# Splitting the first load of V between the sync queue with a DVE cast and casting Pool DMAs, with small DMAs that place the pieces on chosen DMA engines

A Trainium2 kernel in Tile, reviewed for correctness before it was run.

## The reference

~~~python
import numpy as np
def setup_inputs():
    batch, n_heads, seq, head_dim = 8, 12, 1024, 64
    return {
        "attn_weights": np.random.randn(batch, n_heads, seq, seq).astype(np.float32),
        "v": np.random.randn(batch, n_heads, seq, head_dim).astype(np.float32),
    }
def reference(attn_weights: np.ndarray, v: np.ndarray) -> np.ndarray:
    return np.einsum('bhqs,bhsd->bhqd', attn_weights, v).astype(np.float32)
import numpy as _np_drawn
_drawn = setup_inputs
def setup_inputs():
    _np_drawn.random.seed(5946337)
    return _drawn()
~~~

## The kernel before

This version passed the check below.

~~~python
from contextlib import ExitStack
import concourse.bass as bass
import concourse.tile as tile
from concourse import bass_utils, mybir
from concourse.bass import ds, ts
from concourse._compat import with_exitstack
@with_exitstack
def kernel_body(
    ctx: ExitStack,
    tc: tile.TileContext,
    attn_weights: bass.AP,
    v: bass.AP,
    out: bass.AP,
):
    nc = tc.nc
    fp32 = mybir.dt.float32
    bf16 = mybir.dt.bfloat16
    PE, DVE, ACT = (getattr(mybir.EngineType, x) for x in ("PE", "DVE", "Activation"))
    B, H, Q, S = attn_weights.shape
    D = v.shape[-1]
    NH = B * H
    P = 128
    VH = 4
    VP = P // VH
    G = Q // VP // 2
    GH = G // 2
    HP = P // 2
    KW = S // (2 * P)
    SB = S // P
    VB = S // VP // SB
    NV = NH // VH
    NU = 2 * NV
    HELD_FROM = NV - 8
    BY_SYNC = NV - 4
    LOOPED = HELD_FROM
    NO = 8 + 2
    HALVED = NU - 2
    def slot(q):
        return q % 4 if q < LOOPED + 2 else q - LOOPED + 2
    attn_q = attn_weights.rearrange("b (hq four) (p r) s -> (b hq) (four p) (r s)", four=VH, p=VP)
    out_q = out.rearrange("b (hq four) (p r) d -> (b hq) (four p) (r d)", four=VH, p=VP)
    out_2 = out.rearrange("b h q d -> (b h) q d").rearrange(
        "(hq two four) (p r) d -> hq (four p) two (r d)", two=2, four=VH, p=VP
    )
    v_2 = v.rearrange("b h q d -> (b h) q d").rearrange(
        "(hq two four) (p r) d -> hq (four p) two (r d)", two=2, four=VH, p=VP
    )
    def on_dve(g):
        return g % 8 in (0, 2, 4, 5, 7)
    def count_of(g):
        return sum(on_dve(x) == on_dve(g) for x in range(g + 1))
    PER_DVE = sum(on_dve(g) for g in range(G))
    PER_ACT = G - PER_DVE
    with tc.tile_critical(no_gpsimd_drain=True):
        sem = tc.alloc_semaphore
        sb = lambda name, shape, dt: nc.alloc_sbuf_tensor(name, shape, dt).ap()
        ident = sb("ident", [P, P], fp32)
        spread = sb("spread", [P, VB, P], bf16)
        abf = [sb(f"abf{i}", [P, G, S], bf16) for i in range(2)]
        at = sb("at", [P, G, KW, P, 2], bf16)
        vr = sb("vr", [P, 2, VB, SB * D], bf16)
        vbf = sb("vbf", [P, SB, VH, D], bf16)
        ot = sb("ot", [P, GH, P], fp32)
        osb = sb("osb", [P, NO, 2 * G, D], fp32)
        v32 = osb[:, ds(NO - 2, 2)].rearrange("p n r d -> p (n r d)")
        bank = [nc.alloc_psum_tensor(f"bank{i}", [P, 512], fp32).ap() for i in range(8)]
        pt = [b.rearrange("p (k j) -> p k j", k=KW) for b in bank[:4]]
        po = bank[4:6]
        px = bank[6:8]
        s_abf = [sem(f"s_abf{i}") for i in range(2)]
        s_second = {n: sem(f"s_second{n}") for n in range(HALVED, NU)}
        s_v0, s_v = sem("s_v0"), sem("s_v")
        s_osb = [sem(f"s_osb{i}") for i in range(2)]
        s_held, s_end = sem("s_held"), sem("s_end")
        s_t = {True: sem("s_t_dve"), False: sem("s_t_act")}
        s_sp = [sem("s_sp_dve"), sem("s_sp_act")]
        s_m = [sem("s_m_dve"), sem("s_m_act")]
        s_back = sem("s_back")
        s_cp = [sem(f"s_cp{g}") for g in range(G - 4)]
        s_last = [sem("s_last_dve"), sem("s_last_act")]
        s_ot = [sem(f"s_ot{h}") for h in range(2)]
        s_vbf = [sem(f"s_vbf{h}") for h in range(2)]
        s_out, s_fin = sem("s_out"), [sem("s_fin0"), sem("s_fin1")]
        s_memset, s_const, s_vr = sem("s_memset"), sem("s_const"), sem("s_vr")
        s_half, s_free = sem("s_half"), sem("s_free")
        pe = nc.tensor
        def transpose_g(a, g, n):
            if g >= 4:
                pe.wait_ge(s_cp[g - 4], n)
            words = a[:, g].bitcast(fp32).rearrange("p (c k) -> p k c", k=KW)
            for k in range(KW):
                last = pe.matmul(
                    out=pt[g % 4][:, k],
                    lhsT=words[:, k],
                    rhs=ident,
                    is_transpose=True,
                    start=(k == 0),
                    stop=(k == KW - 1),
                )
            last.then_inc(s_t[on_dve(g)])
        def spread_v(two, banks):
            for h, ps in enumerate(banks):
                rows = ds(h * VP, VP)
                for b in range(VB):
                    last = pe.matmul(
                        out=ps,
                        lhsT=spread[rows, b],
                        rhs=vr[rows, two, b],
                        start=(b == 0),
                        stop=(b == VB - 1),
                    )
                last.then_inc(s_sp[h % 2])
        def transpose_back(parts=((0, 4, px[0]), (4, 4, px[1]))):
            for j0, jn, ps in parts:
                for j in range(jn):
                    last = pe.matmul(
                        out=ps[:, ds(j * P, P)],
                        lhsT=ot[:, j0 + j],
                        rhs=ident,
                        is_transpose=True,
                        start=(j == 0),
                        stop=(j == jn - 1),
                    )
                last.then_inc(s_back)
        def multiply(outs, h, half):
            n = 0
            for kw in range(KW):
                for par in range(2):
                    last = pe.matmul(
                        out=outs,
                        lhsT=vbf[:, 2 * kw + par, h],
                        rhs=at[:, ds(half * GH, GH), kw, ds(h * VP, VP), par],
                        start=(n == 0),
                        stop=(n == SB - 1),
                    )
                    n += 1
            return last
        def wait_both(s, n):
            for x in s:
                pe.wait_ge(x, n)
        def pe_unit(i, n, loaded, it):
            pe.wait_ge(*loaded)
            for g in range(G):
                if g == GH:
                    pe.wait_ge(s_half, n)
                transpose_g(abf[i], g, n)
            wait_both(s_ot, n)
            if i == 0:
                pe.wait_ge(s_vr, it)
                odd = pe.snap((it - 1) % 2)
                with pe.If(odd > 0):
                    spread_v(1, po + px)
                with pe.Else():
                    spread_v(0, po + px)
                wait_both(s_vbf, it * 2)
            transpose_back()
            wait_both(s_last, n)
            for hp in range(2):
                for h in range(2):
                    for half in range(2):
                        outs = po[hp][ds(half * D, D), ds(h * GH * VP, GH * VP)]
                        last = multiply(outs, 2 * hp + h, half)
                last.then_inc(s_m[hp])
        pe.wait_ge(s_const, 1 + VH)
        with nc.Fori(1, NV + 1, 1, engines=(PE,)) as it:
            loaded = pe.snap(it * 16)
            second = pe.snap(it * 2)
            first = pe.snap(second - 1)
            pe_unit(0, first, (s_abf[0], loaded), it)
            pe_unit(1, second, (s_abf[1], loaded), it)
        wait_both(s_ot, NU + 1)
        transpose_back()
        def engine(dve):
            eng = nc.vector if dve else nc.scalar
            copy = nc.vector.tensor_copy if dve else nc.scalar.copy
            per = PER_DVE if dve else PER_ACT
            e = 0 if dve else 1
            def spread_copy(h, ps, count):
                eng.wait_ge(s_sp[e], count)
                copy(
                    out=vbf[:, :, h], in_=ps.rearrange("p (k d) -> p k d", k=SB)
                ).then_inc(s_vbf[e])
            def back_copy(rows, j0, jn, ps, count):
                eng.wait_ge(s_back, count)
                return copy(
                    out=rows.rearrange("p (half j) d -> p j half d", half=2)[:, ds(j0, jn)],
                    in_=ps[:, ds(0, jn * P)].rearrange("p (j half d) -> p j half d", half=2, d=D),
                )
            def rows_of(n):
                return osb[:, slot(n // 2), ds(n % 2 * G, G)]
            def back_copies(rows, count, free=None):
                if free is not None:
                    eng.wait_ge(s_free, free)
                for k in range(2):
                    last = back_copy(rows, 4 * k, 4, px[k], count + k + 1)
                last.then_inc(s_out)
            def copy_g(g, count):
                eng.wait_ge(s_t[dve], count)
                ins = copy(
                    out=at[:, g].rearrange("c k j two -> c (k j two)"),
                    in_=bank[g % 4].bitcast(bf16),
                )
                if g < G - 4:
                    ins.then_inc(s_cp[g])
                elif g == (G - 1 if dve else G - 2):
                    ins.then_inc(s_last[e])
            def product(count):
                eng.wait_ge(s_m[e], count)
                copy(
                    out=ot.rearrange("c j (h p) -> c h j p", h=VH)[:, ds(2 * e, 2)],
                    in_=po[e].rearrange("c (h j p) -> c h j p", h=2, j=GH),
                ).then_inc(s_ot[e])
            mine = [g for g in range(G) if on_dve(g) == dve]
            def unit(n, base, rows, free):
                of_t, of_sp, of_back, of_m = base
                for g in mine:
                    copy_g(g, of_t + (n * per + count_of(g)))
                if n % 2 == 0:
                    spread_copy(e, po[e], of_sp + (n + 1))
                    spread_copy(2 + e, px[e], of_sp + (n + 2))
                if not dve:
                    back_copies(rows, of_back + 2 * n, free)
                product(of_m + (n + 1))
            un, iters = (2, NV) if dve else (8, LOOPED // 4)
            with nc.Fori(1, iters + 1, 1, engines=(DVE if dve else ACT,)) as it:
                base = [eng.snap(it * (un * k) - un * k) for k in (per, 1, 2, 1)]
                of_free = None if dve else eng.snap(it * 2 - 1)
                for n in range(un):
                    rows = osb[:, (n - 1) // 2 % 4, ds((n - 1) % 2 * G, G)]
                    free = of_free + n // 4 if n in (1, 5) and not dve else None
                    unit(n, base, rows, free)
            for n in range(un * iters, NU):
                free = LOOPED // 2 + 1 if n == un * iters + 1 else None
                unit(n, (0, 0, 0, 0), rows_of(n - 1), free)
            k = 1 - e
            back_copy(rows_of(NU - 1), 4 * k, 4, px[k], 2 * NU + k + 1).then_inc(s_fin[k])
        nc.vector.memset(ident, 0.0).then_inc(s_memset)
        nc.vector.memset(spread, 0.0).then_inc(s_memset)
        for h in range(2):
            nc.vector.memset(ot[:, :, ds(h * HP, HP)], 0.0).then_inc(s_ot[h])
        nc.vector.wait_ge(s_v0, 16)
        nc.vector.tensor_copy(out=vr.rearrange("p two b x -> p (two b x)"), in_=v32).then_inc(s_vr, 2)
        engine(True)
        engine(False)
        pool = nc.gpsimd
        def load_attn(n):
            pieces = [(0, G)] if n < HALVED else [(0, GH), (GH, GH)]
            for g0, gn in pieces:
                pool.dma_start(
                    out=abf[n % 2][:, ds(g0, gn)].rearrange("p g s -> p (g s)"),
                    in_=attn_q[n // 2][:, ds((n % 2 * G + g0) * S, gn * S)],
                ).then_inc(s_abf[n % 2] if g0 == 0 else s_second[n], 16)
        def load_v(iv):
            pool.dma_start(
                out=vr.rearrange("p two b x -> p two (b x)"), in_=v_2[iv]
            ).then_inc(s_v, 16)
        def store(q, fours, eng, done):
            eng.wait_ge(s_out, 2 * (q + fours) + 1)
            at_slot = osb[:, ds(slot(q), fours)].rearrange("p n r d -> p n (r d)")
            eng.dma_start(
                out=out_2[q // 2] if fours == 2 else out_q[q],
                in_=at_slot if fours == 2 else at_slot[:, 0],
                **({"single_packet": True} if eng is pool else {}),
            ).then_inc(done, 16)
        def store_2(q):
            store(q, 2, pool, s_osb[q // 2 % 2] if q < HELD_FROM else s_held)
        load_attn(0)
        load_attn(1)
        pool.wait_ge(s_memset, 2)
        pool.affine_select(
            out=ident,
            in_=ident,
            compare_op=mybir.AluOpType.not_equal,
            fill=1.0,
            base=0,
            pattern=[[-1, P]],
            channel_multiplier=1,
        ).then_inc(s_const)
        for h in range(VH):
            pool.wait_ge(s_const, h + 1)
            pool.affine_select(
                out=spread[ds(h * VP, VP)],
                in_=spread[ds(h * VP, VP)],
                compare_op=mybir.AluOpType.not_equal,
                fill=1.0,
                base=0,
                pattern=[[1, VB], [-1, P]],
                channel_multiplier=VB,
            ).then_inc(s_const)
        for n in range(NU - 2):
            q, i = n // 2, n % 2
            if i == 0 and q % 2 == 1 and q + 1 < NV:
                for s in s_sp:
                    pool.wait_ge(s, 2 * q + 2)
                load_v((q + 1) // 2)
            pool.wait_ge(s_t[True], (n + 1) * PER_DVE)
            load_attn(n + 2)
            if i == 0 and q % 2 == 0 and 0 < q <= HELD_FROM:
                store_2(q - 2)
        for q in range(HELD_FROM, BY_SYNC, 2):
            store_2(q)
        pool.drain()
        nc.sync.dma_start(
            out=v32.rearrange("p (two x) -> p two x", two=2), in_=v_2[0]
        ).then_inc(s_v0, 16)
        nc.sync.sem_inc(s_free, 2)
        for n in range(-2, NU - 2):
            if n + 2 < HALVED:
                nc.sync.wait_ge(s_abf[n % 2], 16 * ((n + 2) // 2 + 1))
            else:
                nc.sync.wait_ge(s_second[n + 2], 16)
            nc.sync.sem_inc(s_half)
            if n >= 0 and n % 2 == 0:
                q = n // 2
                if q % 2 == 1 and q + 1 < NV:
                    nc.sync.wait_ge(s_v, 16 * ((q + 1) // 2))
                    nc.sync.sem_inc(s_vr, 2)
                if q % 2 == 1 and 1 < q <= HELD_FROM:
                    nc.sync.wait_ge(s_osb[(q - 3) // 2 % 2], 16 * ((q - 3) // 4 + 1))
                    nc.sync.sem_inc(s_free)
        store(NV - 4, 2, nc.sync, s_end)
        store(NV - 2, 1, nc.sync, s_end)
        rows = osb[:, slot(NV - 1)].rearrange("p (u half j) d -> p u half j d", u=2, half=2)
        outs = out_q[NV - 1].rearrange("p (u half j d) -> p u half j d", u=2, half=2, j=GH)
        nc.sync.wait_ge(s_out, NU)
        nc.sync.dma_start(out=outs[:, 0], in_=rows[:, 0]).then_inc(s_end, 16)
        for k in range(2):
            nc.sync.wait_ge(s_fin[k], 1)
            js = ds(4 * k, 4)
            nc.sync.dma_start(out=outs[:, 1, :, js], in_=rows[:, 1, :, js]).then_inc(s_end, 16)
        for k in range(2):
            nc.sync.wait_ge(s_osb[k], 16 * (HELD_FROM // 4))
        nc.sync.wait_ge(s_held, 16 * (BY_SYNC - HELD_FROM) // 2)
        nc.sync.wait_ge(s_end, 16 * 5)
_INS = ['attn_weights', 'v']
_OUTS = [((8, 12, 1024, 64), 'float32')]
def kernel(**inputs):
    import numpy as _np
    import concourse.bacc as _bacc
    import concourse.tile as _tile
    from concourse import mybir as _mybir
    from concourse.bass_utils import run_bass_kernel_spmd as _run
    nc = _bacc.Bacc("TRN2", target_bir_lowering=False, num_devices=1)
    arrays, args = {}, []
    for name in _INS:
        a = _np.ascontiguousarray(inputs[name])
        if a.dtype.kind in "iu":
            a = a.astype(_np.int64)
        arrays[f"in_{name}_dram"] = a
        args.append(nc.dram_tensor(f"in_{name}_dram", a.shape, _mybir.dt.from_np(a.dtype), kind="ExternalInput").ap())
    for i, (shape, dtype) in enumerate(_OUTS):
        dt = _mybir.dt.from_np(_np.dtype(dtype))
        args.append(nc.dram_tensor(f"out_{i}_dram", shape, dt, kind="ExternalOutput").ap())
    with _tile.TileContext(nc) as tc:
        kernel_body(tc, *args)
    r = _run(nc, [arrays], core_ids=[0])
    got = tuple(r.results[0][f"out_{i}_dram"] for i in range(len(_OUTS)))
    return got[0]
~~~

## The change

The first pair of V blocks no longer arrives as one fp32 load that DVE casts whole. Block 0 goes through one fp32 staging slot of `osb` and a half-size DVE copy. Block 1 is cast by three Pool DMAs straight into `vr[:, 1]`, with small `lead` DMAs into a scratch tensor steering which DMA engines take each piece. `s_vr` is raised once per block, so PE can start its first spread as soon as block 0 is ready.

~~~diff
--- before.py
+++ after.py
@@ -61,16 +61,17 @@
         vr = sb("vr", [P, 2, VB, SB * D], bf16)
         vbf = sb("vbf", [P, SB, VH, D], bf16)
         ot = sb("ot", [P, GH, P], fp32)
         osb = sb("osb", [P, NO, 2 * G, D], fp32)
-        v32 = osb[:, ds(NO - 2, 2)].rearrange("p n r d -> p (n r d)")
+        v32 = osb[:, NO - 1].rearrange("p r d -> p (r d)")
+        unused = sb("unused", [13, 16], fp32)
         bank = [nc.alloc_psum_tensor(f"bank{i}", [P, 512], fp32).ap() for i in range(8)]
         pt = [b.rearrange("p (k j) -> p k j", k=KW) for b in bank[:4]]
         po = bank[4:6]
         px = bank[6:8]
         s_abf = [sem(f"s_abf{i}") for i in range(2)]
         s_second = {n: sem(f"s_second{n}") for n in range(HALVED, NU)}
-        s_v0, s_v = sem("s_v0"), sem("s_v")
+        s_v0, s_v1, s_v, s_unused = sem("s_v0"), sem("s_v1"), sem("s_v"), sem("s_unused")
         s_osb = [sem(f"s_osb{i}") for i in range(2)]
         s_held, s_end = sem("s_held"), sem("s_end")
         s_t = {True: sem("s_t_dve"), False: sem("s_t_act")}
         s_sp = [sem("s_sp_dve"), sem("s_sp_act")]
@@ -238,9 +239,9 @@
         nc.vector.memset(spread, 0.0).then_inc(s_memset)
         for h in range(2):
             nc.vector.memset(ot[:, :, ds(h * HP, HP)], 0.0).then_inc(s_ot[h])
         nc.vector.wait_ge(s_v0, 16)
-        nc.vector.tensor_copy(out=vr.rearrange("p two b x -> p (two b x)"), in_=v32).then_inc(s_vr, 2)
+        nc.vector.tensor_copy(out=vr[:, 0].rearrange("p b x -> p (b x)"), in_=v32).then_inc(s_vr)
         engine(True)
         engine(False)
         pool = nc.gpsimd
         def load_attn(n):
@@ -265,8 +266,19 @@
         def store_2(q):
             store(q, 2, pool, s_osb[q // 2 % 2] if q < HELD_FROM else s_held)
         load_attn(0)
         load_attn(1)
+        to, of = vr[:, 1].rearrange("p b x -> p (b x)"), v_2[0][:, 1]
+        def lead(k):
+            pool.dma_start(out=unused[0:k], in_=v_2[0][0:k, 0, 0:16]).then_inc(s_unused, 16)
+        def rows_of_v(p0, p1):
+            pool.dma_start(out=to[p0:p1], in_=of[p0:p1]).then_inc(s_v1, 16)
+        lead(13)
+        rows_of_v(0, 42)
+        lead(5)
+        rows_of_v(42, 122)
+        rows_of_v(122, 128)
+        lead(10)
         pool.wait_ge(s_memset, 2)
         pool.affine_select(
             out=ident,
             in_=ident,
@@ -299,13 +311,14 @@
                 store_2(q - 2)
         for q in range(HELD_FROM, BY_SYNC, 2):
             store_2(q)
         pool.drain()
-        nc.sync.dma_start(
-            out=v32.rearrange("p (two x) -> p two x", two=2), in_=v_2[0]
-        ).then_inc(s_v0, 16)
+        nc.sync.dma_start(out=v32, in_=v_2[0][:, 0]).then_inc(s_v0, 16)
         nc.sync.sem_inc(s_free, 2)
         for n in range(-2, NU - 2):
+            if n == 0:
+                nc.sync.wait_ge(s_v1, 16 * 3)
+                nc.sync.sem_inc(s_vr)
             if n + 2 < HALVED:
                 nc.sync.wait_ge(s_abf[n % 2], 16 * ((n + 2) // 2 + 1))
             else:
                 nc.sync.wait_ge(s_second[n + 2], 16)
@@ -330,8 +343,9 @@
             nc.sync.dma_start(out=outs[:, 1, :, js], in_=rows[:, 1, :, js]).then_inc(s_end, 16)
         for k in range(2):
             nc.sync.wait_ge(s_osb[k], 16 * (HELD_FROM // 4))
         nc.sync.wait_ge(s_held, 16 * (BY_SYNC - HELD_FROM) // 2)
+        nc.sync.wait_ge(s_unused, 16 * 3)
         nc.sync.wait_ge(s_end, 16 * 5)
 _INS = ['attn_weights', 'v']
 _OUTS = [((8, 12, 1024, 64), 'float32')]
 def kernel(**inputs):
~~~

## The check

The check is the build for the chip, then a run in the instruction-level simulator with its race detector on. The run must end, and the outputs must be finite and agree with the reference within bounds. The ways it can end:

A. it passes
B. a data race: two accesses to the same memory (SBUF, PSUM or DRAM) that nothing orders, a PSUM bank conflict among them
C. a semaphore race: a wait that different increments can meet, or an increment or clear that is not ordered with a wait and can change what the wait sees
D. deadlock or hang: instructions wait on each other for ever, whether the build finds the cycle, the simulator stops, or the run times out
E. NaN or inf turns up in an output or on the way
F. wrong values: finite, but they differ from the reference by more than the check allows
G. a read of memory that was never written or still holds another tile's data, or an access out of bounds
H. the build refuses the kernel: no space, an operand or instruction that the hardware rules do not allow, or a check of the builder such as low-precision accumulation
I. the chip stops the program with an error

## The review, before the run

Sizes used: NV=24, NU=48, G=16, NO=10, `vr` = [128, 2, 4, 512] bf16, HELD_FROM=16.

**`s_vr`, the place that deserves the least trust.** Before, DVE alone raised it by 2. Sync's later `sem_inc(s_vr, 2)` was ordered behind that through `s_sp`, `load_v` and `s_v`. Now two engines each raise it by 1:
- DVE: `tensor_copy(out=vr[:, 0]...).then_inc(s_vr)`, after `s_v0`.
- Sync: `if n == 0: wait_ge(s_v1, 16 * 3); sem_inc(s_vr)`.

PE's first trip does `pe.wait_ge(s_vr, it)` with it=1, then `spread_v(0, ...)`, which reads `vr[:, 0]`. Only the DVE increment stands for that half, but either one meets the wait.

Does anything order DVE's increment before sync's? By then sync has waited on `s_abf[0] >= 16`, `s_abf[1] >= 16` and `s_v1 >= 48`. All of these come from Pool DMAs issued before `pool.wait_ge(s_memset, 2)`, and none depends on DVE. Sync issues the `s_v0` load but never waits for it or for the copy. PE's earlier waits do not help either:
- `s_ot >= 1` comes from memsets that precede the copy.
- The `s_cp` waits do come from DVE after the copy, so the data read is in fact ordered: PE passes `s_cp[0]` (g=0 is on DVE) before it reaches `s_vr`. That closes the memory race on `vr[:, 0]`.
- They do not order sync's increment against DVE's increment or against PE's wait.

The semaphore therefore has two unordered +1s and a wait for 1. In likely timing DVE is far earlier, because two 8 MiB loads precede sync's signal. That is timing, not order. Placed after the n=0 wait `s_abf[0] >= 32`, the increment would be ordered: `load_attn(2)` waits for `s_t[True]`, which follows DVE's copies through `s_cp`.

From trip 2 on the counts are right. Wait 2 needs both increments, and each later pair gets +2 from sync. The total is 2 + 11·2 = 24.

**`unused`, second suspicion.** `lead(13)`, `lead(5)` and `lead(10)` all write `unused[0:k]` with no wait between them. Rows 0–4 are written three times and rows 5–9 twice. The Trainium skill's page "DMA: Bandwidth & Descriptors" says that DMAs sharing a queue are not ordered in their writes. The values are identical and nobody reads them, but a detector that treats each DMA as independent would report a write-write race, and early. If it takes one queue as ordered, nothing is reported here.

**Checked and found safe.**
- `vr[:, 1]`: rows 0–42, 42–122 and 122–128 are disjoint and cover 128. All three completions are needed (`s_v1 >= 48`), and PE's wait for 2 carries them. `load_v(1)` overwrites only after both `s_sp` reach 4, meaning two spreads are done.
- `v32` is now slot 9 alone, [128, 2048] fp32, matching `v_2[0][:, 0]` and `vr[:, 0]`. Slot 9 is next written for q=23, long after the DVE read.
- Casts: the fp32→bf16 DMAs go from Pool. The sync load is fp32 to fp32.
- Space: about 198,208 bytes per partition against roughly 212,992 usable.
- `s_unused` and `s_end` are waited for at their full totals, 48 and 80.
- Hang: the three V DMAs and three leads depend on nothing later. Sync gives both first `s_half` signals before waiting on `s_v1`.
- Uninitialised reads and numerics: both `vr` halves are written before use in every simulated order likely to occur. The bf16 cast is the same as before.

Chances: A 0.16, B 0.33, C 0.43, D 0.02, E 0.01, F 0.01, G 0.01, H 0.02, I 0.01.
Forecast: C

## The result

The version failed with a data race.

~~~text
RaceCondition: Single-core race (core 0)
WRITE(unused) without proper synchronization with prior op WRITE(unused) that updates s_unused to 16, but this WRITE only waited on s_unused >= 0. Both are SDMA packets (numbered per (queue, engine) ring, over the whole run, in the order their producers registered them): prior is packets on SWDGE queue 0 (qPoolDynamic) engines 0,1,2,3,4,5,6,7,8,9,10,11,12 (#2 on engine 0); current is packets on SWDGE queue 0 (qPoolDynamic) engines 0,1,2,3,4 (#4 on engine 0): same ring (engine 0), but no packet from #2 up to (not including) #4 carries DMB or WB, and a bit on the later packet itself orders nothi [cut]
Prior Instruction I-1181 :  PL DMACopy out=[dt.float32@unused_set:[[16, 13], [1, 16]]] in=[dt.float32@in_v_dram_set:[[2048, 13], [1, 16]]] queue=qPoolDynamic mode=Copy oob_is_err=True cce_op=AluOpType.bypass single_packet=False ant_dge_precooked=False  update:S[s_unused]+=16
Current Instruction I-1183 :  PL DMACopy out=[dt.float32@unused_set:[[16, 5], [1, 16]]] in=[dt.float32@in_v_dram_set:[[2048, 5], [1, 16]]] queue=qPoolDynamic mode=Copy oob_is_err=True cce_op=AluOpType.bypass single_packet=False ant_dge_precooked=False  update:S[s_unused]+=16
~~~

## The repair

A later version passed the same check. Against the failing version:

~~~diff
--- before.py
+++ after.py
@@ -63,7 +63,7 @@
         ot = sb("ot", [P, GH, P], fp32)
         osb = sb("osb", [P, NO, 2 * G, D], fp32)
         v32 = osb[:, NO - 1].rearrange("p r d -> p (r d)")
-        unused = sb("unused", [13, 16], fp32)
+        unused = sb("unused", [13, 3, 16], fp32)
         bank = [nc.alloc_psum_tensor(f"bank{i}", [P, 512], fp32).ap() for i in range(8)]
         pt = [b.rearrange("p (k j) -> p k j", k=KW) for b in bank[:4]]
         po = bank[4:6]
@@ -268,16 +268,16 @@
         load_attn(0)
         load_attn(1)
         to, of = vr[:, 1].rearrange("p b x -> p (b x)"), v_2[0][:, 1]
-        def lead(k):
-            pool.dma_start(out=unused[0:k], in_=v_2[0][0:k, 0, 0:16]).then_inc(s_unused, 16)
+        def lead(i, k):
+            pool.dma_start(out=unused[0:k, i], in_=v_2[0][0:k, 0, 0:16]).then_inc(s_unused, 16)
         def rows_of_v(p0, p1):
             pool.dma_start(out=to[p0:p1], in_=of[p0:p1]).then_inc(s_v1, 16)
-        lead(13)
+        lead(0, 13)
         rows_of_v(0, 42)
-        lead(5)
+        lead(1, 5)
         rows_of_v(42, 122)
         rows_of_v(122, 128)
-        lead(10)
+        lead(2, 10)
         pool.wait_ge(s_memset, 2)
         pool.affine_select(
             out=ident,
~~~

## Which parts matter

Each of these was run through the same check:

- only the part of the repair at lines 66 to 66 (from `unused = sb("unused", [13, 16], fp32)`) of the failing version: was refused by the build ("AssertionError: in_.size() = 208, out.size() = 624 in_.shape = (13, 16), out.shape = (13, 3, 16) /   line 369, in kernel: kernel_body(tc, *args) /   line 275, in kernel_body: lead(13)")
- only the part of the repair at lines 271 to 280 (from `def lead(k):`) of the failing version: was refused by the build ("AssertionError: in_.size() = 208, out.size() = 13 in_.shape = (13, 16), out.shape = (13,) /   line 369, in kernel: kernel_body(tc, *args) /   line 275, in kernel_body: lead(0, 13)")

## Why

The fault is in the three `lead` calls, which share one destination:

`pool.dma_start(out=unused[0:k], in_=v_2[0][0:k, 0, 0:16]).then_inc(s_unused, 16)`

`lead(13)` writes rows 0–12 of `unused`, `lead(5)` rows 0–4 and `lead(10)` rows 0–9, always all 16 columns. Between them Pool only issues other DMAs. The only wait on `s_unused` is `nc.sync.wait_ge(s_unused, 16 * 3)` at the end of the sync program.

The row counts in the message identify its two instructions. I-1181 writes 13 rows, so it is `lead(13)`. I-1183 writes 5 rows, so it is `lead(5)`. The prior write raises `s_unused` to 16, while the later one "only waited on s_unused >= 0". Rows 0–4, 5·16 = 80 fp32 elements, are written by both.

Being on the same queue does not help. The checker finds both DMAs on engine 0 of SWDGE queue 0, as packets #2 and #4. Its objection is that no packet from #2 up to, but not including, #4 carries DMB or WB. This matches the Trainium skill's "DMA: Bandwidth & Descriptors": descriptors of one ring start in order, but a later one may finish its write before an earlier one.

That both writes carry the same bytes makes no difference to the checker, which compares addresses and order. `lead(10)` overlaps both earlier leads in the same way. The message shown names only the first pair.

The repair declares `unused` as `[13, 3, 16]`, and `lead(i, k)` writes `unused[0:k, i]`. Each call now owns 16 columns: elements 0–15, 16–31 and 32–47 of each row. No two leads share an element, so no order between them is needed. The row counts stay 13, 5 and 10, so the outer sizes of the three DMAs do not change. No wait is added between them. This removes the overlap itself and does not merely hide it from the checker, although the data protected is never read.

The declaration and the indexing are one edit:
- With only the new shape, `unused[0:13]` has 624 elements against a source of 208, and the build refuses.
- With only the new index, `unused[0:13, 0]` has 13 elements against 208, and the build refuses.

These two refusals are about shapes. They say nothing about the race, and both parts are needed.

The rest of the change is not involved. The repair leaves untouched `vr[:, 0]` through `v32`, the three `rows_of_v` DMAs, the `s_v1` wait and the two separate increments of `s_vr`, and the later version passed.

A wait on `s_unused` before each later lead should also order the writes (not run). It would hold Pool until the earlier lead had landed.

Two things are not settled. The engine lists printed for the two leads are not fully explained by what is shown. The message is also cut before its end.

## On a chip

No harm to the result should follow on a chip: all three DMAs copy the same source elements to any row and column they share, and no instruction reads `unused`, so any order of landing leaves the same bytes. The lack of order is real by the Trainium skill's "DMA: Bandwidth & Descriptors", but the harmlessness rests on the code, and no chip run is shown.

## The review in hindsight

The review found the cause and chose another letter. It named the overlap, "Rows 0–4 are written three times", and cited the page saying that one queue does not order writes. It also said that a report would come "early". It then hedged with "If it takes one queue as ordered, nothing is reported here" and gave B 0.33 against C 0.43. Nothing supported that exception. By the rule it had cited, three unordered writes to the same bytes meet the definition of B, whatever values they carry.

The step that moved the forecast was, about `s_vr`: "They do not order sync's increment against DVE's increment or against PE's wait." As a statement it holds, but it was not shown to matter. The review had just established that PE passes `s_cp[0]` before `pe.wait_ge(s_vr, it)`. DVE raises `s_cp[0]` after its `tensor_copy(...).then_inc(s_vr)`, so DVE's increment is already in when PE reaches its wait for 1. Sync's increment can then change nothing that PE relies on, and the wait for 2 needs both.

The later version keeps these `s_vr` lines and passes, so the check does not object to them. That the `s_cp` chain is the reason is an inference.

Program order pointed the same way: the leads are issued in Pool's preamble, while PE reaches `s_vr` only after sixteen `transpose_g` calls and the `s_ot` waits.

## What to carry to other kernels

When a change adds DMAs whose data nobody wants, check their destinations like any others: here two DMA writes to the same bytes with nothing ordering them were reported as a race, even with equal values on one queue. Give each such DMA its own region, and change the allocation and the index together. When two engines raise one semaphore, ask whether an earlier wait of the consumer already covers the increment it needs before calling the count ambiguous.
